# A change to a kernel

A Trainium2 kernel in raw Bass. Each change is traced through the code before it is run; then its result is given, and at the end why.

## The inputs

From the reference program:

~~~python
D_MODEL = 1024
BATCH = 1
SEQ = 256
DEPTH = 2
N_MOD = 6
CONV_CH = 512
CONV_WIDTH = 31
N_HEADS = 8
HEAD_DIM = 64
ATTN_W = N_HEADS * HEAD_DIM
IDX_HEADS = 8
IDX_DIM = 32
TOPK_MAX = 256
Q_BLOCK = 128
ROPE_THETA = 10000.0
INDEX_SCALE = (IDX_DIM ** -0.5) * (IDX_HEADS ** -0.5)
N_BRANCH = 2
N_GROUPS = 4
EXPERTS_PER_GROUP = 8
N_EXPERTS = N_GROUPS * EXPERTS_PER_GROUP
TOP_K_INNER = 2
D_EXPERT = 256
EPS = 1e-6
IN_SIZES = (CONV_CH, CONV_CH, ATTN_W, HEAD_DIM, HEAD_DIM, IDX_HEADS * IDX_DIM, IDX_DIM, IDX_HEADS, N_BRANCH * D_MODEL)
N_IN = 2 * CONV_CH + ATTN_W + 2 * HEAD_DIM + IDX_HEADS * IDX_DIM + IDX_DIM + IDX_HEADS + N_BRANCH * D_MODEL
kernel_name = "hybrid_conformer_dsa_hmoe_adaln"
_drawn_inputs = setup_inputs
def setup_inputs(seed: int = 0) -> dict:
    key = jax.random.key(seed)
    ks = jax.random.split(key, 32)
    f32 = jnp.float32
    def nrm(k, shape, scale):
        return jax.random.normal(k, shape, f32) * scale
    D = D_MODEL
    return {
        "x": nrm(ks[0], (BATCH, SEQ, D), 1.0),
        "c": nrm(ks[1], (BATCH, D), 1.0),
        "w_ada": nrm(ks[2], (DEPTH, D, N_MOD * D), 0.5 * D ** -0.5),
        "b_ada": nrm(ks[3], (DEPTH, N_MOD * D), 0.02),
        "g_norm1": 1.0 + nrm(ks[4], (DEPTH, D), 0.02),
        "w_in": nrm(ks[5], (DEPTH, D, N_IN), D ** -0.5),
        "q_norm_g": 1.0 + nrm(ks[6], (DEPTH, HEAD_DIM), 0.02),
        "k_norm_g": 1.0 + nrm(ks[7], (DEPTH, HEAD_DIM), 0.02),
        "conv_w": nrm(ks[8], (DEPTH, CONV_WIDTH, CONV_CH), CONV_WIDTH ** -0.5),
        "conv_b": nrm(ks[9], (DEPTH, CONV_CH), 0.02),
        "conv_ln_g": 1.0 + nrm(ks[10], (DEPTH, CONV_CH), 0.02),
        "conv_ln_b": nrm(ks[11], (DEPTH, CONV_CH), 0.02),
        "w_conv_out": nrm(ks[12], (DEPTH, CONV_CH, D), CONV_CH ** -0.5),
        "b_conv_out": nrm(ks[13], (DEPTH, D), 0.02),
        "w_attn_out": nrm(ks[14], (DEPTH, ATTN_W, D), ATTN_W ** -0.5),
        "w_out": nrm(ks[15], (DEPTH, D, D), D ** -0.5),
        "g_norm2": 1.0 + nrm(ks[16], (DEPTH, D), 0.02),
        "w_group": nrm(ks[17], (DEPTH, D, N_GROUPS), D ** -0.5),
        "b_group": nrm(ks[18], (DEPTH, N_GROUPS), 0.01),
        "w_router": nrm(ks[19], (DEPTH, D, N_EXPERTS), D ** -0.5),
        "b_router": nrm(ks[20], (DEPTH, N_EXPERTS), 0.01),
        "w_gate": nrm(ks[21], (DEPTH, N_EXPERTS, D, D_EXPERT), D ** -0.5),
        "w_up": nrm(ks[22], (DEPTH, N_EXPERTS, D, D_EXPERT), D ** -0.5),
        "w_down": nrm(ks[23], (DEPTH, N_EXPERTS, D_EXPERT, D), D_EXPERT ** -0.5),
    }
def setup_inputs(seed=0):
    import zlib
    import numpy as np
    out = dict(_drawn_inputs(seed))
    spreads = {}
    factors = {'g_norm1': 5.105,
     'q_norm_g': 8.0,
     'k_norm_g': 8.0,
     'conv_b': 6.818,
     'conv_ln_g': 5.895,
     'conv_ln_b': 8.0,
     'b_conv_out': 8.0,
     'g_norm2': 3.167,
     'b_group': 8.0,
     'b_router': 6.659}
    for name, (base, spread) in spreads.items():
        noise = np.random.default_rng([zlib.crc32(name.encode()), seed]).standard_normal(out[name].shape)
        drawn = base * np.exp(spread * noise) if base else spread * noise
        out[name] = __import__('jax').numpy.asarray(drawn.astype(out[name].dtype))
    for name, factor in factors.items():
        out[name] = (out[name] * factor).astype(out[name].dtype)
    return out
~~~

## The kernel

This version passes the check below. Parts that the changes do not touch are left out, as marked.

~~~python
from collections import namedtuple
from contextlib import ExitStack
import concourse.bass as bass
from concourse import mybir
F32 = mybir.dt.float32
F32R = mybir.dt.float32r
I32 = mybir.dt.int32
ALU = mybir.AluOpType
ACT = mybir.ActivationFunctionType
AX = mybir.AxisListType
P = 128
D = 1024
DC = D // P
T = 256
TC = T // P
DEPTH = 2
N_MOD = 6
CH = 512
CC = CH // P
TAPS = 31
HEADS = 8
HD = 64
IH = 8
ID = 32
ISCALE = (ID ** -0.5) * (IH ** -0.5)
# ... lines 26 to 35 left out
COL_K = COL_Q + HEADS * HD
COL_G = COL_K + 2 * HD + IH * ID + ID + IH
# ... lines 38 to 51 left out
for _name, _n in (("ident", P), ("ones", P), ("before", P), ("fold", P), ("causal", TC * T), ("iota", PAIRS),
                  ("cos_h", TC * HD // 2), ("sin_h", TC * HD // 2), ("cos_i", TC * ID // 2),
                  ("sin_i", TC * ID // 2), ("falling", NE), ("eps", 1)):
# ... lines 55 to 59 left out
for _name, _n in (("b_ada", N_MOD * DC), ("g_norm1", DC), ("g_norm2", DC), ("b_conv_out", DC),
                  ("conv_b", CC), ("conv_ln_g", CC), ("conv_ln_b", CC), ("c", DC)):
# ... lines 62 to 64 left out
N_TAPROWS = TAPS * CC
# ... lines 66 to 89 left out
N_SMALL = DEPTH * 6
def trunk_kernel(nc, w, constants, out):
    with ExitStack() as ctx:
        def sb(name, shape, dt=F32):
            return ctx.enter_context(nc.sbuf_tensor(name, shape, dt))
        def same_memory(name, at, floats):
            return nc.alloc_sbuf_tensor_at(name, [P, floats], F32R, offset=at)[:, :]
        def next_address():
            return (nc.sbuf_base + 31) // 32 * 32
        const = sb("const", [P, N_CONST])
        ring_at = next_address()
        ring = sb("ring", [P, RING])
        xT = sb("xT", [P, DC, T])
        hT_at = next_address()
        hT = sb("hT", [P, DC, T])
        vec = sb("vec", [P, DEPTH, N_ROWS])
        taps = sb("taps", [P, DEPTH, TAPS, CC])
        silu_c = sb("silu_c", [P, DC])
        mod = sb("mod", [P, DEPTH, N_MOD * DC])
        gain = sb("gain", [P, DEPTH, 2, DC])
        qk_gain = sb("qk_gain", [P, DEPTH, HEADS + 1, HD])
        w_route = sb("w_route", [P, DEPTH, DC, GROUPS + NE])
        b_route = sb("b_route", [P, DEPTH, GROUPS + NE])
        std = sb("std", [P, T])
        rstd = sb("rstd", [P, T])
        MIX = {}
        EX = {}
        def lay(table, names, at=0):
            for name, n in names:
                table[name] = (at, at + n)
# ... lines 120 to 126 stand in the diff
        end_ex = lay(EX, (("hn", TC * D), ("onehot", TC * PAIRS), ("weighted", TC * PAIRS), ("spread", 4 * T),
                          ("sorted", DC * PADDED), ("made", DC * PADDED), ("xe", 2 * DC * 2 * BLK),
                          ("rounded", 4 * 2 * FE), ("products", 2 * FE),
                          ("route", 520)))
        arena_at = next_address()
        arena = sb("arena", [P, max(end_mix, end_ex)])
        offs = sb("offs", [1, DEPTH, NBLK, NE], I32)
        flag = sb("flag", [1, DEPTH], I32)
        def mix(name):
            return arena[:, MIX[name][0]:MIX[name][1]]
        def ex(name):
            return arena[:, EX[name][0]:EX[name][1]]
        kvi = mix("kvi").rearrange("p (t n) -> p t n", t=TC)
        qk = mix("qk").rearrange("p (t h d) -> p t h d", t=TC, d=HD)
        tmp = mix("tmp").rearrange("p (t h d) -> p t h d", t=TC, d=HD)
# ... lines 142 to 150 stand in the diff
        attnT = arena[:, MIX["qk"][0]:MIX["qk"][0] + 4 * T].rearrange("p (c t) -> p c t", t=T)
        gates = mix("gates").rearrange("p (b c t) -> p b c t", b=2, c=DC)
        ca = mix("ca").rearrange("p (c t) -> p c t", c=CC)
        cb = mix("cb").rearrange("p (c t) -> p c t", c=CC)
        pad = mix("pad").rearrange("p (c t) -> p c t", c=CC)
        drop = mix("drop").rearrange("p (t s) -> p t s", t=TC)
        iscore = arena[:, MIX["tmp"][0]:MIX["tmp"][0] + TC * T].rearrange("p (t s) -> p t s", t=TC)
        scores0 = mix("cb").rearrange("p (h s) -> p h s", h=HEADS)
        square = hT
        st = mix("stat")
        sumsq, rms = st[:, 0:18], st[:, 18:36]
        top8 = st[:, 36:44]
        rowmax, rowsum, rowinv = st[:, 44:60], st[:, 60:76], st[:, 76:92]
        hn = ex("hn").rearrange("p (t d) -> p t d", t=TC)
        onehot = ex("onehot").rearrange("p (t s) -> p t s", t=TC)
        weighted = ex("weighted").rearrange("p (t s) -> p t s", t=TC)
        spread = ex("spread").rearrange("p (j t) -> p j t", t=T)
        sorted_x = ex("sorted").rearrange("p (c s) -> p c s", c=DC)
        made = ex("made").rearrange("p (c s) -> p c s", c=DC)
        made_n = arena[:, 0:4 * D].rearrange("p (j d) -> p j d", d=D)
# ... lines 171 to 177 stand in the diff
        half_size = 4 * 2 * FE
        rounded = [[same_memory("rounded_0_0", arena_at + 4 * EX["rounded"][0], half_size),
                    same_memory("rounded_0_1", hT_at, half_size)],
                   [same_memory("rounded_1_0", arena_at, half_size),
                    same_memory("rounded_1_1", arena_at + 4 * half_size, half_size)]]
        hn_rounded = same_memory("hn_rounded", arena_at + 4 * (EX["made"][0] + 2 * PADDED), TC * D).rearrange(
            "p (t d) -> p t d", t=TC)
        hn_rest = same_memory("hn_rest", arena_at + 4 * EX["hn"][0], TC * D).rearrange("p (t d) -> p t d", t=TC)
        sorter = same_memory("sorter", arena_at + 4 * EX["onehot"][0], TC * PAIRS).rearrange(
            "p (t s) -> p t s", t=TC)
        rounded = [[half.rearrange("p (g c n) -> p g c n", g=2, c=4) for half in pair] for pair in rounded]
        ring_rest = same_memory("ring_rest", ring_at, RING)
        products = ex("products")
        act_g = std[:, :]
        hid = rstd[:, :].rearrange("p (f s) -> p f s", f=FC)
        rt = ex("route")
        small = {}
        end_small = lay(small, (("member", TC * NE), ("logits", TC * (GROUPS + NE)), ("g_max", TC), ("g_shift", TC * GROUPS),
                    ("g_exp", TC * GROUPS), ("g_one", TC * GROUPS), ("best", TC), ("e_in", TC * NE), ("top_a", TC),
                    ("top_b", TC), ("hot_a", TC * NE), ("hot_b", TC * NE), ("gap", TC), ("gap_exp", TC),
                    ("count", NE), ("start", NE), ("place", TC * NE), ("slot_a", TC), ("slot_b", TC),
                    ("weight_a", TC), ("weight_b", TC)))
        assert end_small <= 520
        def small_tile(name, per_token=False):
            t = rt[:, small[name][0]:small[name][1]]
            return t.rearrange("p (t e) -> p t e", t=TC) if per_token else t
        member, logits, e_in = small_tile("member", True), small_tile("logits", True), small_tile("e_in", True)
        hot_a, hot_b, place = small_tile("hot_a", True), small_tile("hot_b", True), small_tile("place", True)
        g_shift, g_exp, g_one = small_tile("g_shift"), small_tile("g_exp"), small_tile("g_one", True)
        g_shift3, g_exp3 = small_tile("g_shift", True), small_tile("g_exp", True)
# ... lines 208 to 219 left out
        ident, ones, before, fold, iota = k("ident"), k("ones"), k("before"), k("fold"), k("iota")
# ... lines 221 to 231 left out
        ps = ctx.enter_context(nc.psum_tensor("ps", [P, 8, 512], F32))
# ... lines 233 to 246 left out
        EACH_LAYER = dict(
            sq_ready=2 * 4, ssq_ready=2, std_ready=2, scaled=2 * 4, gain_ready=2, h_ready=2 * DC, index_rotated=1, q_rms_ready=1,
            q_std_ready=1, q_rotated=1, turn_done=4, turn_kept=4, index_done=2, index_kept=2, index_read=1,
            att_done=3, att_masked=3, att_max=3, att_exp=2 * HEADS, prob_turned=6, prob_kept=6, pv_done=2,
            attn_ready=2, attn_turned=1, attn_kept=1, conv_ready=1, mean_ready=1, centred=1, ln_sq_ready=1,
            var_ready=1, ln_std_ready=1, ln_ready=1, conv_act_ready=CC, ya_done=3, ya_used=4, yc_done=3,
            merged_ready=4, out_done=2, pad_zero=1, logits_done=1, group_shifted=1, group_exp=1, gap_ready=1,
# ... lines 254 to 261 left out
            def at(self, n):
                return self.sem, n + self.base if self.base else n
# ... lines 264 to 342 left out
        def _(pe):
            mm = nc.tensor.matmul
# ... lines 345 to 359 left out
            for l in range(DEPTH):
# ... lines 361 to 369 left out
                def run_block():
# ... lines 371 to 374 left out
                        pe.wait_ge(*s.block_kept.at(j - 1))
                    if BLOCKS[j] in ("KVI", "Q"):
                        n = N_KVI if BLOCKS[j] == "KVI" else 512
                        wt = item(DC, DC * n)
                        for t in range(TC):
                            for c in range(DC):
                                if t == 0:
                                    pe.wait_ge(*s.h_ready.at(c + 1))
                                last = mm(ps[:, bank + t, 0:n], hT[:, c, t * P:(t + 1) * P], wt[:, c, :],
                                          start=c == 0, stop=c == DC - 1)
                    else:
                        wt = item(DC)
                        for n in range(4):
                            for c in range(DC):
                                last = mm(ps[:, bank + n // 2, (n % 2) * T:(n % 2 + 1) * T],
                                          wt[:, c, n * P:(n + 1) * P], hT[:, c, :], start=c == 0, stop=c == DC - 1)
                    last.then_inc(s.item_used.sem, 1)
                def sum_modulation(bank, partial, used):
                    for n in range(4 * 4):
                        if n % 4 == 0:
                            pe.wait_ge(*s.ada_used.at(used - 3 + n // 4))
                        for half in (0, P // 2):
                            c0 = (n % 4) * P + half
                            last = mm(ps[half:half + P // 2, bank, n:n + 1], partial[:, n // 4, c0:c0 + P // 2],
                                      ones[:, 0:1], start=True, stop=True)
                    last.then_inc(s.mod_summed.sem, 1)
                def sum_over_channels(dst, src, chunks):
                    for c in range(chunks):
                        last = mm(dst, ones, src[:, c, :], start=c == 0, stop=c == chunks - 1)
                    return last
# ... lines 405 to 422 stand in the diff
                    for c in range(DC):
                        if c % 2 == 0:
                            pe.wait_ge(*s.sq_ready.at(4 * (n - 1) + c // 2 + 1))
                        last = mm(ps[:, 7, 0:T], ones, square[:, c, :], start=c == 0, stop=c == DC - 1)
                    last.then_inc(s.ssq_ready.sem, 1)
                sum_squares(1)
                if l == 0:
                    sum_modulation(2, partial_first, 4)
                run_block()
                run_block()
                run_block()
                pe.wait_ge(*s.index_rotated.at(1))
                pe.wait_ge(*s.q_rotated.at(1))
                groups = ((("i", 0), ("i", 1)), (("i", 2), ("q", 4)), (("q", 0), ("q", 1)), (("q", 2), ("q", 3)))
                for g, group in enumerate(groups):
                    if g == 3:
                        pe.wait_ge(*s.turn_kept.at(1))
                    for half, (kind, n) in enumerate(group):
                        for t in range(TC):
                            src = ir[:, t, 4 * n:4 * n + 4, :] if kind == "i" else qr[:, t, 2 * n:2 * n + 2, :]
                            o = half * T + t * P
                            last = turn(ps[:, 4 + g % 3, o:o + P], src.rearrange("p h d -> p (h d)"))
                    last.then_inc(s.turn_done.sem, 1)
                pe.wait_ge(*s.turn_kept.at(4))
                index_unit(0)
                run_block()
                pe.wait_ge(*s.index_kept.at(1))
                index_unit(1)
                run_block()
                pe.wait_ge(*s.index_kept.at(2))
                sum_modulation(6, partial_early, n_ada + 4)
                attention_unit(0, 0)
                pe.wait_ge(*s.att_masked.at(1))
                attention_unit(1, 0)
                run_block()
                pe.wait_ge(*s.att_masked.at(2))
                attention_unit(1, 1)
                run_block()
                pe.wait_ge(*s.att_exp.at(8))
                for g in range(2):
                    for i in range(4):
                        last = turn(ps[:, 6 + g, i * P:(i + 1) * P], scores0[:, 4 * g + i, :])
                    last.then_inc(s.prob_turned.sem, 1)
# ... lines 466 to 473 stand in the diff
                    if g >= 2:
                        pe.wait_ge(*s.prob_kept.at(2 + g - 1))
                    for i in range(2):
                        for sc in range(TC):
                            last = turn(ps[:, 6 + g % 2, (2 * i + sc) * P:(2 * i + sc + 1) * P],
                                        scores[:, 2 * g + i, sc * P:(sc + 1) * P])
                    last.then_inc(s.prob_turned.sem, 1)
# ... lines 481 to 488 stand in the diff
                for c in range(4):
                    for t in range(TC):
                        last = turn(ps[:, 6 + c // 2, (c % 2) * T + t * P:(c % 2) * T + (t + 1) * P],
                                    attn[:, t, 2 * c:2 * c + 2, :].rearrange("p h d -> p (h d)"))
                last.then_inc(s.attn_turned.sem, 1)
                pe.wait_ge(*s.attn_kept.at(1))
# ... lines 495 to 510 stand in the diff
                    for c in range(4):
                        last = mm(ps[:, 4 + n // 2, (n % 2) * T:(n % 2 + 1) * T], wt[:, c, n * P:(n + 1) * P],
                                  ca[:, c, :], start=c == 0, stop=c == 3)
                    if n % 2 and n < DC - 1:
                        last.then_inc(s.yc_done.sem, 1)
                last.then_inc(s.item_used.sem, 1)
                pe.wait_ge(*s.ya_used.at(4))
                for n in range(DC):
                    if n == 4:
                        sum_modulation(4, partial_late, n_ada + 8)
                    if n % 4 == 0:
                        wt = item(DC)
                    for c in range(DC):
                        if n == 0:
                            pe.wait_ge(*s.merged_ready.at(c // 2 + 1))
                        last = mm(ps[:, n // 2, (n % 2) * T:(n % 2 + 1) * T],
                                  wt[:, c, (n % 4) * P:(n % 4 + 1) * P], merged[:, c, :],
                                  start=c == 0, stop=c == DC - 1)
                    if n % 4 == 3:
                        last.then_inc(s.item_used.sem, 1)
                    elif n % 2:
                        last.then_inc(s.out_done.sem, 1)
                sum_squares(2)
                if l + 1 < DEPTH:
                    sum_modulation(5, partial_next, n_ada + 12)
                for c in range(DC):
                    pe.wait_ge(*s.h_ready.at(DC + c + 1))
                    for t in range(TC):
                        last = mm(ps[:, 4 + 2 * t, 0:GROUPS + NE], hT[:, c, t * P:(t + 1) * P],
# ... lines 540 to 547 left out
                mm(ps[:, 5, 0:NE], before, member[:, 0, :], start=True, stop=True)
                mm(ps[:, 5, NE:2 * NE], ones, member[:, 0, :], start=True, stop=False)
                mm(ps[:, 5, NE:2 * NE], before, member[:, 1, :], start=False, stop=True)
                mm(ps[:, 5, 2 * NE:3 * NE], ones, member[:, 0, :], start=True, stop=False)
                mm(ps[:, 5, 2 * NE:3 * NE], ones, member[:, 1, :], start=False, stop=True).then_inc(s.rank_done.sem, 1)
                pe.wait_ge(*s.hn_rest_ready.at(4))
                pe.wait_ge(*s.onehot_ready.at(TC))
                for c in range(DC):
                    if c >= 4:
                        pe.wait_ge(*s.sorted_kept.at(c - 3))
                    for part in (hn_rounded, hn_rest):
                        for t in range(TC):
                            last = mm(ps[:, c % 4, :], part[:, t, c:D:DC], sorter[:, t, :],
# ... lines 561 to 568 left out
                def gate_up(slot, b, x_block, e):
                    rest = [gate_up_rest(slot)[:, :, 4 * h:4 * h + 4, :] for h in range(2)]
                    n = 0
                    for weights, ready in ((rounded[b], s.rounded_ready), (rest, s.rest_ready)):
                        for half in range(2):
                            pe.wait_ge(*ready.at(e * 2 + half + 1))
                            for c in range(4):
                                last = mm(ps[:, 0, :].rearrange("p (g n) -> p g n", g=2),
# ... lines 577 to 580 left out
                def fold_products(used=None):
                    for f in range(2 * FC):
                        last = mm(ps[:, 1, f * P:(f + 1) * P], products[:, f * P:(f + 1) * P], fold, start=True, stop=True)
# ... lines 584 to 586 left out
                def down(slot, bank):
                    wt = expert_down(slot)
                    for c in range(DC):
                        for f in range(FC):
                            last = mm(ps[:, bank + c // 4, c % 4 * P:(c % 4 + 1) * P], wt[:, f, c * P:(c + 1) * P],
# ... lines 592 to 643 left out
                        pe.wait_ge(*s.made_kept.at(g - 3))
                    for i in range(4):
                        last = turn(ps[:, 4 + g % 4, i * P:(i + 1) * P], made[:, 4 * half + i, j * P:(j + 1) * P])
                    last.then_inc(s.made_turned.sem, 1)
                for c in range(DC):
                    for j in range(4):
                        if c == 0:
                            pe.wait_ge(*s.made_kept.at(2 * j + 2))
                        last = mm(ps[:, c // 2, (c % 2) * T:(c % 2 + 1) * T], made_n[:, j, c * P:(c + 1) * P],
                                  spread[:, j, :], start=j == 0, stop=j == 3)
                    if c % 2:
                        last.then_inc(s.final_done.sem, 1)
            pe.wait_ge(*sig[DEPTH - 1].x_ready.at(12))
            for g in range(4):
                t, half = g // 2, g % 2
                for i in range(4):
                    last = turn(ps[:, 4 + g, i * P:(i + 1) * P], xT[:, 4 * half + i, t * P:(t + 1) * P])
                last.then_inc(y_turned, 1)
        @block.gpsimd
        def _(pool):
            for l in range(DEPTH):
                pool.dma_start(qk_gain[:, l, 0:HEADS, :],
                               w["q_norm_g"][l:l + 1, :].unsqueeze(1).to_broadcast([P, HEADS, HD])).then_inc(small_in, 16)
                pool.dma_start(qk_gain[:, l, HEADS, :], w["k_norm_g"][l:l + 1, :].to_broadcast([P, HD])).then_inc(small_in, 16)
                pool.dma_start(w_route[:, l, :, 0:GROUPS],
                               w["w_group"][l].rearrange("(c p) n -> p c n", p=P)).then_inc(small_in, 16)
                pool.dma_start(w_route[:, l, :, GROUPS:],
                               w["w_router"][l].rearrange("(c p) n -> p c n", p=P)).then_inc(small_in, 16)
                pool.dma_start(b_route[:, l, 0:GROUPS], w["b_group"][l:l + 1, :].to_broadcast([P, GROUPS])).then_inc(small_in, 16)
                pool.dma_start(b_route[:, l, GROUPS:], w["b_router"][l:l + 1, :].to_broadcast([P, NE])).then_inc(small_in, 16)
# ... lines 674 to 679 stand in the diff
                pool.memset(sorted_x[:, :, PAIRS:PADDED], 0.0).then_inc(s.tail_zero.sem, 1)
                for g in range(4):
                    pool.wait_ge(*s.hn_kept.at(g + 1))
                    part = slice((g % 2) * 512, (g % 2 + 1) * 512)
                    pool.tensor_tensor(hn_rest[:, g // 2, part], hn[:, g // 2, part], hn_rounded[:, g // 2, part],
                                       ALU.subtract).then_inc(s.hn_rest_ready.sem, 1)
        @block.scalar
        def _(act):
            activate = nc.scalar.activation
            act.wait_ge(vec_kept, 2)
            activate(silu_c[:, :], row(0, "c"), ACT.Silu).then_inc(silu_c_ready, 1)
            for p in range(4):
                act.wait_ge(x_turned, p + 1)
                nc.scalar.copy(xT[:, 2 * p:2 * p + 2, :].rearrange("p c t -> p (c t)"),
                               ps[:, 3 + p, :]).then_inc(sig[0].x_ready.sem, 1)
            for l in range(DEPTH):
                s = sig[l]
                at = Place()
                def keep_block():
                    j = at.block
                    at.block += 1
                    b, bank = BLOCKS[j], 2 * (j % 2)
                    act.wait_ge(*s.item_used.at(j + 1))
                    pair = ps[:, bank:bank + 2, :].rearrange("p b (n t) -> p (b n) t", t=T)
                    if b == "KVI":
                        nc.scalar.copy(qk[:, :, HEADS, :], ps[:, bank:bank + 2, 0:HD])
                        last = nc.scalar.copy(kvi, ps[:, bank:bank + 2, 0:N_KVI])
                    elif b == "Q":
                        last = nc.scalar.copy(qk[:, :, 0:HEADS, :].rearrange("p t h d -> p t (h d)"),
                                              ps[:, bank:bank + 2, :])
                    elif b == "CA":
                        last = nc.scalar.copy(ca, pair)
                    elif b == "CB":
                        last = activate(cb, pair, ACT.Sigmoid)
                    else:
                        g = j - 4
                        last = activate(gates[:, g // 2, 4 * (g % 2):4 * (g % 2) + 4, :], pair, ACT.Sigmoid)
                    last.then_inc(s.block_kept.sem, 1)
                def norm(n, shift):
                    act.preload_act_table(ACT.Sqrt)
                    for p in range(4):
                        act.wait_ge(*s.x_ready.at(4 * (n - 1) + p + 1))
                        activate(square[:, 2 * p:2 * p + 2, :], xT[:, 2 * p:2 * p + 2, :],
                                 ACT.Square).then_inc(s.sq_ready.sem, 1)
                    act.wait_ge(*s.ssq_ready.at(n))
                    activate(std[:, :], ps[:, 7, 0:T], ACT.Sqrt, bias=eps, scale=1.0 / D).then_inc(s.std_ready.sem, 1)
                    act.wait_ge(*s.gain_ready.at(n))
                    for c in range(DC):
                        if c % 2 == 0:
                            act.wait_ge(*s.scaled.at(4 * (n - 1) + c // 2 + 1))
                        activate(hT[:, c, :], hT[:, c, :], ACT.Identity, bias=modulation(l, shift)[:, c:c + 1],
                                 scale=gain[:, l, n - 1, c:c + 1]).then_inc(s.h_ready.sem, 1)
                act.wait_ge(const_in, 16)
                norm(1, SHIFT1)
                keep_block()
                keep_block()
                act.wait_ge(*s.q_rms_ready.at(1))
                activate(rms, sumsq, ACT.Sqrt, bias=eps, scale=1.0 / HD).then_inc(s.q_std_ready.sem, 1)
# ... lines 738 to 745 stand in the diff
                    if u == 1:
                        act.wait_ge(*s.index_read.at(1))
                    activate(scores[:, :, 0:n].rearrange("p (b g) s -> p b g s", g=2),
                             ps[:, 4:8, 0:2 * n].rearrange("p b (g s) -> p b g s", s=n),
                             ACT.Relu).then_inc(s.index_kept.sem, 1)
                def exponentials(u):
                    act.wait_ge(*s.att_max.at(u + 1))
                    for h in (range(HEADS) if u == 0 else range(4 * (u - 1), 4 * u)):
                        tile = scores0[:, h, :] if u == 0 else scores[:, h, :]
                        i = (HEADS if u else 0) + h
                        activate(tile, tile, ACT.Exp, bias=rowmax[:, i:i + 1],
                                 accum_out=rowsum[:, i:i + 1]).then_inc(s.att_exp.sem, 1)
                keep_index(0)
                keep_block()
                keep_index(1)
                keep_block()
                exponentials(0)
                keep_block()
                exponentials(1)
                exponentials(2)
                keep_block()
                for g in range(2):
                    act.wait_ge(*s.prob_turned.at(g + 1))
                    nc.scalar.copy(probsT[:, 4 * g:4 * g + 4, 0:P],
                                   ps[:, 6 + g, :].rearrange("p (h t) -> p h t", t=P)).then_inc(s.prob_kept.sem, 1)
                act.wait_ge(*s.pv_done.at(1))
                for g in range(4):
                    act.wait_ge(*s.prob_turned.at(2 + g + 1))
                    nc.scalar.copy(probsT[:, 2 * g:2 * g + 2, :],
                                   ps[:, 6 + g % 2, :].rearrange("p (h t) -> p h t", t=T)).then_inc(s.prob_kept.sem, 1)
# ... lines 776 to 781 stand in the diff
                activate(std[:, :], ps[:, 7, T:2 * T], ACT.Sqrt, bias=eps, scale=1.0 / CH).then_inc(s.ln_std_ready.sem, 1)
                act.wait_ge(*s.ln_ready.at(1))
                for c in range(CC):
                    activate(ca[:, c, :], cb[:, c, :], ACT.Silu, bias=row(l, "conv_ln_b")[:, c:c + 1],
                             scale=row(l, "conv_ln_g")[:, c:c + 1]).then_inc(s.conv_act_ready.sem, 1)
                norm(2, SHIFT2)
                for g in range(4):
                    act.wait_ge(*s.hn_turned.at(g + 1))
                    part = slice((g % 2) * 512, (g % 2 + 1) * 512)
                    nc.scalar.copy(hn_rounded[:, g // 2, part], ps[:, g, :])
                    nc.scalar.copy(hn[:, g // 2, part], ps[:, g, :]).then_inc(s.hn_kept.sem, 1)
                act.wait_ge(*s.group_shifted.at(1))
                activate(g_exp, g_shift, ACT.Exp).then_inc(s.group_exp.sem, 1)
                act.wait_ge(*s.gap_ready.at(1))
                activate(gap_exp, gap, ACT.Exp).then_inc(s.gap_exp.sem, 1)
                def round_half(slot, b, half):
                    nc.scalar.copy(rounded[b][half],
                                   gate_up_of(slot)[:, :, 4 * half:4 * half + 4, :]).then_inc(s.rounded_ready.sem, 1)
                act.wait_ge(gate_up_in[l][0], 32)
                round_half(0, 0, 0)
                round_half(0, 0, 1)
                for c in range(DC):
                    act.wait_ge(*s.sorted_done.at(c + 1))
                    nc.scalar.copy(sorted_x[:, c, 0:PAIRS], ps[:, c % 4, :]).then_inc(s.sorted_kept.sem, 1)
                act.wait_ge(*s.offs_ready.at(1))
                act.wait_ge(*s.weighted_ready.at(TC))
                big = act.value_load(flag[0:1, l:l + 1], min_val=0, max_val=1)
                starts = offs[0:1, l].rearrange("q b e -> q (b e)")
                def store(n, bank):
                    at = act.value_load(starts[0:1, bass.ds(n, 1)], min_val=0, max_val=PAIRS)
                    return nc.scalar.copy(made[:, :, bass.ds(at, BLK)],
# ... lines 813 to 819 left out
                with act.If(big == 0):
                    act.preload_act_table(ACT.Silu)
# ... lines 822 to 827 left out
                    def step(e, r, j, store_last=True, round_next=True):
                        act.wait_ge(*s.gu_done.at(e + 1))
                        nc.scalar.copy(products, ps[:, 0, :]).then_inc(s.products_kept.sem, 1)
# ... lines 831 to 853 left out
                with act.Else():
                    act.preload_act_table(ACT.Silu)
                    act.sem_inc(s.y_stored.sem, 1)
                    def step_slow(e, b, stored):
                        n = e * NBLK + b
                        act.wait_ge(*s.gu_done.at(n + 2))
                        nc.scalar.copy(products, ps[:, 0, :]).then_inc(s.products_kept.sem, 1)
# ... lines 861 to 879 left out
                for g in range(8):
                    act.wait_ge(*s.made_turned.at(g + 1))
                    nc.scalar.copy(made_n[:, g // 2, (g % 2) * 512:(g % 2 + 1) * 512],
                                   ps[:, 4 + g % 4, :]).then_inc(s.made_kept.sem, 1)
            for g in range(4):
                act.wait_ge(y_turned, g + 1)
                nc.scalar.copy(y_nat[:, g // 2, (g % 2) * 512:(g % 2 + 1) * 512], ps[:, 4 + g, :]).then_inc(y_kept, 1)
        @block.vector
        def _(dve):
# ... lines 889 to 906 left out
            for l in range(DEPTH):
# ... lines 908 to 964 left out
                index = kvi[:, :, 2 * HD:2 * HD + (IH + 1) * ID].rearrange("p t (h d) -> p t h d", d=ID)
                iweight = kvi[:, :, N_KVI - IH:N_KVI]
                rotate(ir, index, cos_i, sin_i, IH + 1, ID // 2)
                v.tensor_copy(ir[:, :, IH + 1:IH + 4, :],
                              ir[:, :, IH:IH + 1, :].to_broadcast([P, TC, 3, ID])).then_inc(s.index_rotated.sem, 1)
# ... lines 970 to 977 left out
                do(tt(qk, qk, rms.rearrange("p (t h) -> p t h", t=TC).unsqueeze(3).to_broadcast(
                    [P, TC, HEADS + 1, HD]), ALU.mult))
                do(tt(qk, qk, qk_gain[:, l].unsqueeze(1).to_broadcast([P, TC, HEADS + 1, HD]), ALU.mult))
                rotate(qr, qk, cos_h, sin_h, HEADS + 1, HD // 2)
                v.tensor_copy(qr[:, :, HEADS + 1, :], qr[:, :, HEADS, :]).then_inc(s.q_rotated.sem, 1)
                ada_item(partial_early)
                def add_index(t, heads):
                    n = (t + 1) * P
                    acc = iscore[:, t, 0:n]
                    for h in heads:
# ... lines 988 to 993 left out
                        if h < IH - 1 or t > 0:
# ... lines 995 to 1004 left out
                        do(v.match_replace(out=work, in_to_replace=top8, in_values=work, imm_value=TAKEN))
                    do(ts(drop[:, t, 0:n], work, 0.5 * TAKEN, NEG, ALU.is_gt, ALU.mult))
                    do(tt(drop[:, t, 0:n], drop[:, t, 0:n], causal[:, t, 0:n], ALU.add))
                def mask(u):
                    t = 0 if u == 0 else 1
                    dve.wait_ge(*s.att_done.at(u + 1))
                    if u == 0:
                        dst, heads, n, i = scores0, HEADS, P, 0
                    else:
                        dst, heads, n, i = scores[:, 4 * (u - 1):4 * u, :], 4, T, HEADS + 4 * (u - 1)
                    stt(out=dst, in0=ps[:, 4:6, :].rearrange("p b (h s) -> p (b h) s", s=n), scalar=HD ** -0.5,
                        in1=drop[:, t, 0:n].unsqueeze(1).to_broadcast([P, heads, n]),
                        op0=ALU.mult, op1=ALU.add).then_inc(s.att_masked.sem, 1)
                    dve.wait_ge(*s.att_masked.at(u + 1))
                    red(rowmax[:, i:i + heads], dst, AX.X, ALU.max, negate=True).then_inc(s.att_max.sem, 1)
                at_tap = {}
                def convolve(a, b):
                    for tap in range(a, b):
                        for c in range(CC):
                            src, wt = pad[:, c, tap:tap + T], taps[:, l, tap, c:c + 1]
                            if tap == 0:
                                ins = ts(ca[:, c, :], src, wt, row(l, "conv_b")[:, c:c + 1], ALU.mult, ALU.add)
                            else:
                                dve.wait_ge(dve_step, at_tap[c])
                                ins = stt(out=ca[:, c, :], in0=src, scalar=wt, in1=ca[:, c, :],
                                          op0=ALU.mult, op1=ALU.add)
                            at_tap[c] = mark(ins)
                def normalise(t):
                    dve.wait_ge(*s.pv_done.at(t + 1))
                    do(v.reciprocal(rowinv[:, 8 * t:8 * t + 8], rowsum[:, 8 * t:8 * t + 8]))
# ... lines 1035 to 1042 stand in the diff
                            mark(last)
                    last.then_inc(s.attn_ready.sem, 1)
                dve.wait_ge(*s.index_kept.at(1))
                add_index(0, range(IH))
                select(0)
                dve.wait_ge(*s.block_kept.at(4))
                dve.wait_ge(*s.pad_zero.at(1))
                mark(tt(pad[:, :, TAPS - 1:], ca, cb, ALU.mult))
                dve.wait_ge(*s.index_kept.at(2))
                add_index(1, range(IH))
                select(1)
                keep_modulation(l, 1, 6, summed + 1)
                mask(0)
                mask(1)
                convolve(0, 12)
                mask(2)
                convolve(12, 22)
                normalise(0)
                normalise(1)
                convolve(22, TAPS - 1)
                for c in range(CC):
                    dve.wait_ge(dve_step, at_tap[c])
                    src, wt = pad[:, c, TAPS - 1:], taps[:, l, TAPS - 1, c:c + 1]
                    ins = stt(out=ca[:, c, :], in0=src, scalar=wt, in1=ca[:, c, :], op0=ALU.mult, op1=ALU.add)
                    if c < CC - 1:
                        mark(ins)
                    else:
                        ins.then_inc(s.conv_ready.sem, 1)
                sync()
                dve.wait_ge(*s.mean_ready.at(1))
                dve.wait_ge(*s.conv_ready.at(1))
                stt(out=cb, in0=ps[:, 7, 0:T].unsqueeze(1).to_broadcast([P, CC, T]), scalar=-1.0 / CH, in1=ca,
# ... lines 1075 to 1077 left out
                tt(cb, cb, rstd[:, :].unsqueeze(1).to_broadcast([P, CC, T]), ALU.mult).then_inc(s.ln_ready.sem, 1)
# ... lines 1079 to 1086 left out
                for p in range(4):
                    if p < 3:
                        ada_item(partial_late)
# ... lines 1090 to 1102 left out
                ada_item(partial_late)
# ... lines 1104 to 1191 left out
                def keep_rest(e, slot, b, half):
                    chunks = slice(4 * half, 4 * half + 4)
# ... lines 1194 to 1259 left out
def shape_constants():
# ... lines 1261 to 1274 left out
    for tag, dim in (("h", HD), ("i", ID)):
# ... lines 1276 to 1298 left out
~~~

## The check

Each version is built for the chip and then run in the instruction-level simulator with its race detector on. The run must end, and the outputs must be finite and agree with the reference within bounds. A version can fail by a data race, a semaphore race, a deadlock, NaN or inf, wrong values, a read of memory that it has not written, or a refusal by the build. The simulator fills memory that was never written with NaN and refuses most reads of bytes that still belong to an earlier tile. The race detector takes semaphore waits and drains, with what follows from them, as order. Queue order serves between TensorE's matmuls and transposes, except in the row-tile case below; on another engine it does not order a compute instruction's write after an earlier compute instruction's read, whatever the distance. It also counts as data races, when nothing orders them, two engines on one PSUM bank and 32-partition quadrant, reads included; two matmuls from different row tiles of one tiling mode into one bank and quadrant; and two Pool instructions in which different Q7 cores both read or both write the same 16 partitions, the cores being counted from each operand's start partition. A wait on an engine's compute instruction covers its earlier compute instructions. Most reads of SBUF or PSUM bytes last written under another tensor's name are refused, padding included.

## Change 1, to the kernel above

~~~diff
--- before.py
+++ after.py
@@ -120,7 +120,7 @@
                 at += n
             return at
         end_mix = lay(MIX, (("kvi", TC * N_KVI), ("qk", TC * (HEADS + 1) * HD), ("tmp", TC * (HEADS + 1) * HD),
-                            ("qr", TC * (HEADS + 2) * HD), ("ir", TC * (IH + 4) * ID), ("turned", 8 * T),
+                            ("qr", TC * (HEADS + 2) * HD), ("ir", TC * (IH + 4) * ID), ("turned", 9 * T),
                             ("scores", HEADS * T), ("probsT", HEADS * T), ("gates", 2 * DC * T),
                             ("ca", CC * T), ("cb", CC * T), ("pad", CC * (T + TAPS - 1)),
                             ("drop", TC * T), ("stat", 160)))
@@ -142,9 +142,10 @@
         qr = mix("qr").rearrange("p (t h d) -> p t h d", t=TC, d=HD)
         ir = mix("ir").rearrange("p (t h d) -> p t h d", t=TC, d=ID)
         turned = mix("turned").rearrange("p (n t) -> p n t", t=T)
-        IQT, IKT, KT, QT = 0, 2, 3, 4
+        IQT, QT, KT = 0, 4, (3, 8)
         scores = mix("scores").rearrange("p (h s) -> p h s", h=HEADS)
         probsT = mix("probsT").rearrange("p (h t) -> p h t", h=HEADS)
+        index_kt = probsT[:, 0:4, :]
         merged = mix("scores").rearrange("p (c t) -> p c t", c=DC)
         attn = arena[:, MIX["qr"][0]:MIX["qr"][0] + TC * HEADS * HD].rearrange(
             "p (t h d) -> p t h d", t=TC, d=HD)
@@ -171,7 +172,7 @@
         assert 4 * D <= EX["spread"][0]
         partial_first = mix("gates")[:, DC * T:].rearrange("p (i n) -> p i n", i=4)
         partial_early = mix("gates")[:, DC * T:].rearrange("p (i n) -> p i n", i=4)
-        partial_late = mix("turned").rearrange("p (i n) -> p i n", i=4)
+        partial_late = mix("turned")[:, 0:8 * T].rearrange("p (i n) -> p i n", i=4)
         partial_next = mix("probsT").rearrange("p (i n) -> p i n", i=4)
         xe = same_memory("xe", arena_at + 4 * EX["xe"][0], 2 * DC * 2 * BLK).rearrange(
             "p (b c h s) -> p b c h s", b=2, c=DC, h=2)
@@ -405,18 +406,16 @@
                 def index_unit(t):
                     n = (t + 1) * P
                     for h in range(IH):
-                        q = slice(ID * (h % 4), ID * (h % 4 + 1))
                         last = mm(ps[:, 4 + h % 4, (h // 4) * n:(h // 4 + 1) * n],
-                                  turned[q, IQT + h // 4, t * P:(t + 1) * P], turned[q, IKT, 0:n],
+                                  turned[:, IQT + h // 4, t * P:(t + 1) * P], index_kt[:, h % 4, 0:n],
                                   start=True, stop=True)
                     last.then_inc(s.index_done.sem, 1)
                 def attention_unit(t, half):
                     n = (t + 1) * P
                     for h in (range(HEADS) if t == 0 else range(4 * half, 4 * half + 4)):
-                        q = slice(HD * (h % 2), HD * (h % 2 + 1))
                         at = h // 2 if t == 0 else h // 2 % 2
                         last = mm(ps[:, 4 + h % 2, at * n:(at + 1) * n],
-                                  turned[q, QT + h // 2, t * P:(t + 1) * P], turned[q, KT, 0:n],
+                                  turned[:, QT + h // 2, t * P:(t + 1) * P], turned[:, KT[h % 2], 0:n],
                                   start=True, stop=True)
                     last.then_inc(s.att_done.sem, 1)
                 def sum_squares(n):
@@ -466,8 +465,8 @@
                 pe.wait_ge(*s.prob_kept.at(2))
                 pe.wait_ge(*s.att_masked.at(3))
                 for h in range(HEADS):
-                    last = mm(ps[:, 4, h * HD:(h + 1) * HD], probsT[:, h, 0:P], kvi[:, 0, HD:2 * HD],
-                              start=True, stop=True)
+                    last = mm(ps[:, 4 + h // 4, (h % 4) * P:(h % 4 + 1) * P], probsT[:, h, 0:P],
+                              kvi[:, 0, HD:HD + P], start=True, stop=True)
                 last.then_inc(s.pv_done.sem, 1)
                 pe.wait_ge(*s.att_exp.at(16))
                 for g in range(4):
@@ -481,8 +480,8 @@
                 pe.wait_ge(*s.prob_kept.at(6))
                 for h in range(HEADS):
                     for sc in range(TC):
-                        last = mm(ps[:, 5, h * HD:(h + 1) * HD], probsT[:, h, sc * P:(sc + 1) * P],
-                                  kvi[:, sc, HD:2 * HD], start=sc == 0, stop=sc == TC - 1)
+                        last = mm(ps[:, 6 + h // 4, (h % 4) * P:(h % 4 + 1) * P], probsT[:, h, sc * P:(sc + 1) * P],
+                                  kvi[:, sc, HD:HD + P], start=sc == 0, stop=sc == TC - 1)
                 last.then_inc(s.pv_done.sem, 1)
                 run_block()
                 pe.wait_ge(*s.attn_ready.at(2))
@@ -495,16 +494,18 @@
                 pe.wait_ge(*s.block_kept.at(len(BLOCKS)))
                 wt = item(4)
                 for n in range(DC):
+                    if n == 2:
+                        pe.wait_ge(*s.conv_ready.at(1))
+                        sum_over_channels(ps[:, 7, 0:T], ca, CC).then_inc(s.mean_ready.sem, 1)
+                    if n == 4:
+                        pe.wait_ge(*s.ln_sq_ready.at(1))
+                        sum_over_channels(ps[:, 7, T:2 * T], ca, CC).then_inc(s.var_ready.sem, 1)
                     for c in range(4):
                         last = mm(ps[:, n // 2, (n % 2) * T:(n % 2 + 1) * T], wt[:, c, n * P:(n + 1) * P],
                                   attnT[:, c, :], start=c == 0, stop=c == 3)
                     if n % 2 and n < DC - 1:
                         last.then_inc(s.ya_done.sem, 1)
                 last.then_inc(s.item_used.sem, 1)
-                pe.wait_ge(*s.conv_ready.at(1))
-                sum_over_channels(ps[:, 7, 0:T], ca, CC).then_inc(s.mean_ready.sem, 1)
-                pe.wait_ge(*s.ln_sq_ready.at(1))
-                sum_over_channels(ps[:, 7, T:2 * T], ca, CC).then_inc(s.var_ready.sem, 1)
                 pe.wait_ge(*s.conv_act_ready.at(CC))
                 wt = item(4)
                 for n in range(DC):
@@ -674,6 +675,9 @@
             for l in range(DEPTH):
                 s = sig[l]
                 pool.wait_ge(*s.x_ready.at(4))
+                pool.memset(turned[:, KT[0], :], 0.0)
+                pool.memset(turned[:, KT[1], :], 0.0)
+                pool.memset(index_kt, 0.0)
                 pool.memset(pad[:, :, 0:TAPS - 1], 0.0).then_inc(s.pad_zero.sem, 1)
                 pool.wait_ge(*s.ssq_ready.at(2))
                 pool.wait_ge(*s.mod_summed.at(2 + (l == 0) + (l + 1 < DEPTH)))
@@ -738,8 +742,17 @@
                 keep_block()
                 for g in range(4):
                     act.wait_ge(*s.turn_done.at(g + 1))
-                    nc.scalar.copy(turned[:, 2 * (0, 1, 2, 3)[g]:2 * (0, 1, 2, 3)[g] + 2, :],
-                                   ps[:, 4 + g % 3, :].rearrange("p (n t) -> p n t", t=T)).then_inc(s.turn_kept.sem, 1)
+                    both = ps[:, 4 + g % 3, :].rearrange("p (n t) -> p n t", t=T)
+                    if g == 1:
+                        act.wait_ge(*s.pad_zero.at(1))
+                        for q in range(4):
+                            rows = slice(ID * q, ID * (q + 1))
+                            nc.scalar.copy(index_kt[rows, q, :], both[rows, 0, :])
+                        nc.scalar.copy(turned[0:HD, KT[0], :], both[0:HD, 1, :])
+                        last = nc.scalar.copy(turned[HD:P, KT[1], :], both[HD:P, 1, :])
+                    else:
+                        last = nc.scalar.copy(turned[:, 2 * g:2 * g + 2, :], both)
+                    last.then_inc(s.turn_kept.sem, 1)
                 def keep_index(u):
                     act.wait_ge(*s.index_done.at(u + 1))
                     n = (u + 1) * P
@@ -776,6 +789,7 @@
                 keep_block()
                 act.wait_ge(*s.attn_turned.at(1))
                 nc.scalar.copy(attnT, ps[:, 6:8, :].rearrange("p b (n t) -> p (b n) t", t=T)).then_inc(s.attn_kept.sem, 1)
+                act.preload_act_table(ACT.Sqrt)
                 act.wait_ge(*s.centred.at(1))
                 activate(ca, cb, ACT.Square).then_inc(s.ln_sq_ready.sem, 1)
                 act.wait_ge(*s.var_ready.at(1))
@@ -1035,8 +1049,9 @@
                     units = 1 if t == 0 else 2
                     n = HEADS // units
                     for u in range(units):
+                        out_v = ps[:, 4:6, :] if t == 0 else ps[:, 6 + u, :].rearrange("p (q s) -> p q s", q=2)
                         last = tt(attn[:, t, u * n:(u + 1) * n, :].rearrange("p (c q) d -> p q c d", q=2),
-                                  ps[:, 4 + t, u * n * HD:(u + 1) * n * HD].rearrange("p (q c d) -> p q c d", q=2, d=HD),
+                                  out_v.rearrange("p q (c d) -> p q c d", d=P)[:, :, :, 0:HD],
                                   rowinv[:, 8 * t + u * n:8 * t + (u + 1) * n].rearrange("p (q c) -> p q c", q=2)
                                   .unsqueeze(3).to_broadcast([P, 2, n // 2, HD]), ALU.mult)
                         if u < units - 1:
~~~

### Trace

1. Hunks in order.
 - `turned` grows from 8*T to 9*T floats.
 - `IKT` goes, `KT` becomes (3, 8), and `index_kt` is a view of `probsT[:, 0:4, :]`.
 - `partial_late` is cut to 8*T.
 - `index_unit` and `attention_unit` use all 128 rows, reading `index_kt` and `turned[:, KT[h % 2]]`.
 - The first value product writes banks 4 and 5, the second banks 6 and 7, both with `kvi[:, ., HD:HD + P]`.
 - The mean and variance sums (bank 7) move inside the ya loop, at n == 2 and n == 4.
 - Pool gains three memsets before `pad_zero`.
 - ACT's turn copies split at g == 1 behind `pad_zero.at(1)`.
 - ACT gains a Sqrt table preload.
 - `normalise` reads through the new `out_v`.

2. Layout. MIX sums to 848+1152+1152+1280+768+2304+2048+2048+4096+1024+1024+1144+512+160 = 19560 floats, 256 more than before. The arena grows by at most 1 KiB. RING and the constants are left out, so no total can be formed. EX offsets and the `same_memory` addresses hang on `arena_at`, `hT_at` or `ring_at`, which all precede the growth. `partial_late` needs 4 x 512 = 2048 = 8*256 floats, so its rearrange is exact.

3. Who fills the key tiles? Group g = 1 is `(("i", 2), ("q", 4))`. `ir` heads 8..11 are four copies of the index key, and `qr` heads 8 and 9 are the key twice. Bank 5 holds them in columns 0:256 and 256:512. For q = 0, rows 0:32 go to `index_kt[0:32, 0, :]`; for q = 3, rows 96:128 go to `index_kt[96:128, 3, :]`. `KT[0]` = 3 gets rows 0:64 and `KT[1]` = 8 gets rows 64:128. Groups 0, 2 and 3 fill slots 0-1, 4-5 and 6-7, which match IQT = 0 and QT = 4. Slot 2 is not written here, and no index or attention matmul reads it.

4. Are the other rows defined? Pool memsets `turned[:, 3]`, `turned[:, 8]` and `index_kt`, all under the arena's name, then increments `pad_zero` on the fourth memset. ACT waits `pad_zero.at(1)` before its partial copies, which covers the earlier memsets. PE waits `turn_kept.at(4)` before `index_unit(0)`, so zeros and copies are both ordered before its reads. Each ACT slice starts at 0, 32, 64 or 96. Pool touches SBUF only, all four memsets start at partition 0, and each core keeps its own partitions.

5. Values. For h = 5, the index product reads query slot 1 against `index_kt[:, 1]`; only rows 32:64 are nonzero, which is head 5's block. For h = 3 in attention, query slot 5 meets `KT[1]`, rows 64:128, the second head of that pair. The zero rows multiply finite queries and add nothing. Each product is `start=True, stop=True` on its own columns, and the index banks are 4..7 as before.

6. Can the memsets hit live bytes? In layer 0, `x_ready.at(4)` follows ACT's `vec_kept` wait and all four x copies. The prologue's staging lines are left out, so where the taps were staged cannot be checked. In layer 1, the `x_ready` count of 12 at the last layer's end indicates that the next layer's first four increments follow the final sums. PE reached those sums after the last `made_kept`, ACT's last arena work of the layer. `partial_next` in `probsT` was summed before the expert phase. Pool's own `hn_rest` reads and writes are ordered through `hn_rest_ready`, PE and `x_ready`. No old reader in the printed lines remains open.

7. Reuse of `probsT`: ACT writes groups 0:4 after `prob_turned.at(1)`. PE increments that long after `index_unit(1)`, so the index reads are over.

8. Value products. For t = 0, slot h goes to bank 4 + h//4, columns (h%4)*128. PE has waited `att_masked.at(3)`, after which DVE's last mask reads of banks 4 and 5 are done. For t = 1, banks 6 and 7 are written after `prob_kept.at(6)`, ACT's last read of both. The stationary slots are `probsT` rows already copied. `kvi` columns 64:192 are V plus 64 columns of index query; ACT copied all 424 columns, so the extra operands are finite and written.

9. Head order in `normalise`. Slot q*4 + c at t = 0 sits in bank 4+q, column c*128, and `out_v` with d = P reads [q, c, 0:64]. At t = 1, unit u, slot 4u + 2q + c is at column (2q + c)*128 of bank 6+u; s = 256 split by 128 gives the same. Both operands are [P, 2, n/2, 64] with one PSUM input. Only the V half is read.

10. Bank reuse. DVE reads banks 4 and 5 in `normalise(0)` while PE works in 6 and 7. The second product no longer touches bank 5, and the attention turn into 6 and 7 waits `attn_ready.at(2)`, after DVE's last read. The yc matmuls in banks 4..7 wait `conv_act_ready`, later still.

11. Could the hoisted sums lock up? At n == 2 PE waits `conv_ready`. Printed DVE code before it needs `pv_done`, `att_done`, `index_kept`, `pad_zero`, `mod_summed` and block 4 from other engines, all already supplied. At n == 4 PE waits `ln_sq_ready`, which needs `mean_ready`, then DVE's centring, then ACT's Square. ACT's preceding work is the block and `attn_turned`, both passed. The attention-output item is released later, but no ada item is printed between `conv_ready` and `ln_ready`. Lines 1075 to 1077 are left out.

12. Bank 7 and `ca` under the hoist. PE waited `attn_kept.at(1)`, so ACT's read of 6:8 is over. The mean lands in 0:T. DVE reads it before `centred`, and ACT's Square overwrites `ca` after `centred`. The variance follows `ln_sq_ready`, so no reader of bank 7 overlaps it; its bit clearing hurts no open sum. The ya groups use banks 0..3, and the inner `last` is local, so `ya_done` and `item_used` keep their counts.

13. The preload only selects a table. The Trainium skill's "ScalarE: Activation LUTs" says that a pass of the compiler back end puts a load before every activation that needs one, so Square, Sqrt and the later Silu remain served.

14. Weighing. No printed line yields a fault. The riskiest new access is Pool's zeroing of arena bytes beside ACT's partial copies; `act.wait_ge(*s.pad_zero.at(1))` closes it, with `x_ready.at(4)` guarding the earlier layer. The remaining doubt is unseen prologue staging and the space total. The forecast is a pass.

Verdict before the run: it passes the check (chance of passing: 85 in 100).

### Result

The version passed the check.

## Why change 1 passed

A near version failed with a data race:

~~~text
RaceCondition: Serialization hazard (Pool instruction with Q7 core 0 writing SBUF partitions 64-79 then Pool instruction with Q7 core 4 writing SBUF partitions 64-79): the earlier instruction is Pool instruction #17 and engine Pool is only synchronized with Pool instructions through #4 when the current instruction issues; two Q7 cores both reading, or both writing, the same 16 SBUF partitions at the same time can corrupt data and hang the Pool engine (seen on trn2 hardware). Make the Pool engine wait for the earlier instruction's completion before it issues the current one.
Earlier instruction:
[cut]
~~~

From that version to this one:

~~~diff
--- before.py
+++ after.py
@@ -676,6 +676,6 @@
                 s = sig[l]
                 pool.wait_ge(*s.x_ready.at(4))
-                pool.memset(turned[HD:P, KT[0], :], 0.0)
-                pool.memset(turned[0:HD, KT[1], :], 0.0)
+                pool.memset(turned[:, KT[0], :], 0.0)
+                pool.memset(turned[:, KT[1], :], 0.0)
                 pool.memset(index_kt, 0.0)
                 pool.memset(pad[:, :, 0:TAPS - 1], 0.0).then_inc(s.pad_zero.sem, 1)
~~~

The easiest place to break was Pool's run of memsets. `turned[:, KT[0], :]`, `turned[:, KT[1], :]`, `index_kt` and the `pad` memset all cover 128 partitions from partition 0, with no wait between them. Core k therefore writes partitions 16k to 16k+15 in each, and no two cores write the same 16.

In the near version, `turned[HD:P, KT[0], :]` starts at partition 64. Cores are counted from the operand's start, so core 0 writes 64-79. The following full memset gives 64-79 to core 4. The message names exactly cores 0 and 4 on 64-79. The pair is likely that memset and the `index_kt` one, since `turned[0:HD, KT[1], :]` between them reaches only partitions 0-63. The bytes differ; the shared partitions are enough. The deciding rule, with its counting from the start partition, comes from the check and the message. The Trainium skill's "GPSIMD Engine Reference" adds that consecutive Pool instructions are no barrier between cores.

Zeroing whole tiles is safe for the data because ACT runs `act.wait_ge(*s.pad_zero.at(1))` before it copies the key rows. `pad_zero` is raised on the last memset, and PE reads only after `turn_kept.at(4)`. The simulator pass settles nothing about the chip.

The trace in hindsight. The forecast was right. Step 4 decided it: "all four memsets start at partition 0, and each core keeps its own partitions" is the fact that separates the two versions, joined there to the `pad_zero.at(1)` and `turn_kept.at(4)` order. The sum of 19560 floats, the slots for heads 5 and 3, and the bank columns of the value products recount correctly. Step 6 rested on left-out staging lines and on a reading of `x_ready` counts across layers; step 11 rested partly on left-out lines 1075 to 1077. The pass settles those doubts for this check, and the open space total too.

To carry over. When a change adds consecutive Pool instructions with no wait between them, list each operand's start partition and count the Q7 cores from it: a slice starting at partition 64 next to a full-height one puts two cores on the same 16 partitions, even where the bytes are disjoint.
